# A change to a kernel

A Trainium2 kernel in raw Bass. Each change is traced through the code before it is run; then its result is given, and at the end why.

## The inputs

From the reference program:

~~~python
D_MODEL = 1024
BATCH = 1
SEQ = 512
DEPTH = 1
DEC_BATCH = 1
DEC_SEQ = 64
PAST_LEN = 128
CHUNK = 64
H_M = 4
HD_M = 128
D_M = H_M * HD_M
CONV_W = 4
H_FOX = 8
HD_FOX = 64
D_FOX = H_FOX * HD_FOX
FOX_BLOCK = 128
H_MEM = 4
HD_MEM = 128
D_MEM = H_MEM * HD_MEM
N_MEM = 256
N_BRANCH = 3
SPLIT_SIZES = (D_M, D_M, D_M, D_M, H_M, H_M, D_FOX, D_FOX, D_FOX, H_FOX, D_MEM, N_BRANCH * D_MODEL)
N_IN = 4 * D_M + 2 * H_M + 3 * D_FOX + H_FOX + D_MEM + N_BRANCH * D_MODEL
PEER_HEADS = 8
PEER_DQ = 256
N_KEYS = 128
N_EXPERTS = N_KEYS * N_KEYS
PEER_TOPK = 16
PEER_BLOCK = 256
EPS = 1e-6
kernel_name = 'hybrid_mlstm_fox_peer_stream'
~~~

The reference program's inputs, by name, type and shape:

~~~text
x_prompt: float32 [1, 512, 1024]
x_sample: float32 [1, 64, 1024]
mem_prompt: float32 [1, 256, 1024]
cache_fox_k: float32 [1, 1, 128, 8, 64]
cache_fox_v: float32 [1, 1, 128, 8, 64]
cache_fox_lf: float32 [1, 1, 128, 8]
state_mlstm_c: float32 [1, 1, 4, 128, 128]
state_mlstm_n: float32 [1, 1, 4, 128]
state_mlstm_m: float32 [1, 1, 4]
state_conv: float32 [1, 1, 3, 1024]
cache_mem_k: float32 [1, 1, 256, 4, 128]
cache_mem_v: float32 [1, 1, 256, 4, 128]
norm_mix: float32 [1, 1024]
w_in: float32 [1, 1024, 7184]
conv_w: float32 [1, 4, 1024]
conv_b: float32 [1, 1024]
b_m_i: float32 [1, 4]
b_m_f: float32 [1, 4]
norm_m_head: float32 [1, 512]
b_fox_f: float32 [1, 8]
norm_mem: float32 [1, 1024]
w_mem_kv: float32 [1, 1024, 1024]
w_up_m: float32 [1, 512, 1024]
w_up_f: float32 [1, 512, 1024]
w_up_c: float32 [1, 512, 1024]
w_out: float32 [1, 1024, 1024]
norm_ffn: float32 [1, 1024]
peer_wq: float32 [1, 1024, 2048]
peer_keys: float32 [1, 8, 2, 128, 128]
peer_u: float32 [1, 16384, 1024]
peer_v: float32 [1, 16384, 1024]
norm_final: float32 [1024]
~~~

## The kernel

This version passes the check below. Parts that the changes do not touch are left out, as marked.

~~~python
from contextlib import ExitStack
import concourse.bass as bass
from concourse import mybir
F32 = mybir.dt.float32
BF16 = mybir.dt.bfloat16
U32 = mybir.dt.uint32
ALU = mybir.AluOpType
ACT = mybir.ActivationFunctionType
AX = mybir.AxisListType
P = 128
D = 1024
KT = D // P
TP, TS = 512, 64
T = TP + TS
HALF = T // 2
NTT = 5
NMEM = 256
PAST = 128
HM, HF, HC = 4, 8, 4
FD = 64
NB = 3
EPS = 1e-6
NPH = 8
NKEY = 128
TOPK = 16
NHC = NPH * 2
NCH = 128
# ... lines 28 to 48 stand in the diff
NBLK = T // TBLK
GT = 4
BODY = RING
# ... lines 52 to 56 left out
N_MD, N_MA = 13, 13
def attention_items():
    items = [("fox", 2 * hp + hh, qi) for hp in range(HF // 2) for qi in range(NTT) for hh in range(2)]
    return items + [("mem", h, qi) for h in range(HC) for qi in range(NTT)]
def out_slot(kind, h):
    return h // 2 if kind == "fox" else 4 + h
def columns(kind, qi):
    if kind == "mem":
        return NMEM
    return (qi + 1) * P if qi < 4 else PAST + TS
def scale_of(kind):
    return FD ** -0.5 if kind == "fox" else 128 ** -0.5
# ... lines 69 to 74 stand in the diff
        BASE = (nc.sbuf_base + 63) // 64 * 64
        used = [BASE]
        def place(name, offset, shape, dt):
            return nc.alloc_sbuf_tensor_at(name, shape, dt, offset=offset)
# ... lines 79 to 86 left out
        def sem(name):
            return ctx.enter_context(nc.semaphore(name))
        ps = ctx.enter_context(nc.psum_tensor("ps", [P, 8, 512], F32))
        xT = sb("xT", [P, KT, T], F32)
        act_hi = sb("act_hi", [P, KT, T], BF16)
        act_lo = sb("act_lo", [P, KT, T], BF16)
        raw = sb("raw", [P, RAW, 1024], F32)
        w_hi = sb("w_hi", [P, RING, 1024], BF16)
        w_lo = sb("w_lo", [P, RING, 1024], BF16)
        par = sb("par", [P, N_PAR], F32)
        ones = sb("ones", [P, P], F32)
        ident = sb("ident", [P, P], F32)
# ... lines 99 to 102 left out
        epsb = sb("epsb", [P, 1], F32)
        oneb = sb("oneb", [P, 1], F32)
        ARENA = used[0]
        proj = place("proj", ARENA, [P, 24, T], F32)
        proj_b = place("proj_b", ARENA, [P, 24, 2, T], BF16)
# ... lines 108 to 114 left out
        mv = sb("mv", [P, NTT, 512], F32)
        fv = sb("fv", [P, NTT, 512], F32)
        qz = place("qz", V0, [P, 2, 2, T], F32)
        mg_hi = place("mg_hi", V0, [P, KT, T], BF16)
        mg_lo = place("mg_lo", V0 + KT * T * 2, [P, KT, T], BF16)
# ... lines 120 to 125 left out
        kpast = sb("kpast", [P, HF // 2, PAST], F32)
        vpast = sb("vpast", [P, 512], F32)
        W0 = used[0]
        wk = sb("wk", [P, 5, T], F32)
        R0 = used[0]
        lsig = sb("lsig", [40, T], F32)
        m_row = sb("m_row", [4, T], F32)
        nM = sb("nM", [4, T], F32)
# ... lines 134 to 139 stand in the diff
        sm = sb("sm", [P, 2, TS], F32)
        ws = sb("ws", [P, 8], F32)
        c0 = sb("c0", [P, HM, P], F32)
        n0 = sb("n0", [P, HM], F32)
        m0b = sb("m0b", [P, HM], F32)
        m0 = sb("m0", [4, 1], F32)
        xs = place("xs", W0 + 2 * T * 4, [P, KT, 3 + TS], F32)
        assert used[0] <= nc.sbuf_usable_end, used[0] - nc.sbuf_usable_end
        S = place("S", ARENA, [P, NTT, NHC, NKEY], F32)
# ... lines 149 to 180 left out
        Hb = sb("Hb", [P, 2, GRP, T], F32)
        wb = sb("wb", [P, 2, T], F32)
        fin_sq = sb("fin_sq", [P, KT, T], F32)
# ... lines 184 to 189 stand in the diff
        keys_in = sem("keys_in")
        consts, filled = sem("consts"), sem("filled")
        n_sq, n_ssq, n_rms, n_inv = sem("n_sq"), sem("n_ssq"), sem("n_rms"), sem("n_inv")
        n_scaled, n_hi, n_lo = sem("n_scaled"), sem("n_hi"), sem("n_lo")
        t_evac, nat_evac = sem("t_evac"), sem("nat_evac")
        row_dve, row_act, c_turned, cS_ready = sem("row_dve"), sem("row_act"), sem("c_turned"), sem("cS_ready")
        xs_ready, conv_step, conv_y, conv_done = sem("xs_ready"), sem("conv_step"), sem("conv_y"), sem("conv_done")
        early_out, late_out, conv_out = sem("early_out"), sem("late_out"), sem("conv_out")
        m_bc, m_s, m_arg, m_exp, m_mask = sem("m_bc"), sem("m_s"), sem("m_arg"), sem("m_exp"), sem("m_mask")
        m_sw, m_acc, m_act, m_dve, m_ssq = sem("m_sw"), sem("m_acc"), sem("m_act"), sem("m_dve"), sem("m_ssq")
        m_kt, m_st = sem("m_kt"), sem("m_st")
        q_apart, cum_zero = sem("q_apart"), sem("cum_zero")
# ... lines 202 to 209 stand in the diff
        b_col, b_hot, b_prod, b_evac, b_written = (
            sem("b_col"), sem("b_hot"), sem("b_prod"), sem("b_evac"), [sem("b_written0"), sem("b_written1")])
        h_written = [sem("h_written0"), sem("h_written1")]
        gh_in = [sem("gh_in0"), sem("gh_in1")]
        gelu_done, w_mul, w_hi_done, w_lo_done = sem("gelu_done"), sem("w_mul"), sem("w_hi_done"), sem("w_lo_done")
        v_ready, acc_done = sem("v_ready"), sem("acc_done")
        y_out = sem("y_out")
        items = attention_items()
# ... lines 218 to 297 left out
        def _(act):
# ... lines 299 to 324 left out
            def high_half(n, k, load_count=None):
                act.wait_ge(raw_loaded[k % RAW], load_count)
                act.activation(w_hi[:, k % RING, :], raw[:, k % RAW, :], ACT.Copy).then_inc(hi_ready, 1)
            def high_unit(n):
                if n >= RING:
                    act.wait_ge(unit_used, n - RING + 1)
                high_half(n, n, 16 * (n // RAW + 1))
# ... lines 332 to 342 left out
            root(1, wk[:, 1, :].rearrange("p (a b) -> p a b", a=2), ps[:, 0:2, 0:HALF])
            for n in range(RAW, RING):
                high_unit(n)
            high(1, mix_h, act_hi)
# ... lines 347 to 383 stand in the diff
            act.dma_start(o["m_p"], m_row[:, TP - 1:TP]).then_inc(late_out, 16)
# ... lines 385 to 390 stand in the diff
                    rows = P if j < 4 else TS
                    act.wait_ge(m_arg, q + 1)
                    buf = wk[0:rows, j % 2, 0:n]
                    act.activation(buf, buf, ACT.Exp).then_inc(m_exp, 1)
                    if j == 0:
                        act.wait_ge(m_bc, h + 1)
                        act.activation(sm[:, 0, :], ps[:, 3, 0:TS], ACT.Exp, bias=m0b[:, h:h + 1]).then_inc(m_act, 1)
                        act.activation(wk[:, 2, 0:TP], ps[:, 4, :], ACT.Exp, scale=-1.0).then_inc(m_act, 1)
                        act.activation(wk[:, 2, TP:T], ps[:, 3, TS:2 * TS], ACT.Exp, scale=-1.0).then_inc(m_act, 1)
                        act.wait_ge(m_dve, N_MD * h + 1)
# ... lines 401 to 422 stand in the diff
                act.wait_ge(a_tr, i + 1)
                if i >= 2:
                    act.wait_ge(a_pv, i - 1)
                dst = wk[:, 2 + i % 2, 0:512]
                if qi < 4:
                    act.activation(dst[:, 0:nb * P], ps[:, 2 + i % 2, 0:nb * P], ACT.Copy).then_inc(a_pt, 1)
                elif kind == "mem":
                    act.activation(dst.rearrange("p (b t) -> p b t", b=4)[:, 0:2, 0:TS],
                                   ps[:, 2 + i % 2, :].rearrange("p (b t) -> p b t", b=4)[:, 0:2, 0:TS],
                                   ACT.Copy).then_inc(a_pt, 1)
                else:
                    act.activation(dst[:, 0:TS], ps[:, 2 + i % 2, 0:TS], ACT.Copy)
                    act.activation(dst[0:TS, P:P + TS], ps[0:TS, 2 + i % 2, P:P + TS], ACT.Copy).then_inc(a_pt, 1)
            def out_high(i):
                kind, h, qi = items[i]
# ... lines 438 to 446 stand in the diff
                act.wait_ge(a_neg, i + 1)
                if i >= 2:
                    act.wait_ge(a_tr, i - 1)
                act.activation(wk[0:n, i % 2, 0:cols], ps[0:n, i % 2, 0:cols], ACT.Exp,
                               bias=st[0:n, i % 2, 0:1], scale=scale_of(kind),
# ... lines 452 to 491 stand in the diff
            act.dma_start(keys[:, :, :], a["keysT"]).then_inc(keys_in, 16)
            root(2, wk[:, 1, :].rearrange("p (a b) -> p a b", a=2), ps[:, 4:6, 0:HALF])
            high(2, proj[:, 8:8 + KT, :], act_hi)
            for q in range(NHC):
                n = U_WQ + q
                act.wait_ge(unit_used, n + 1)
# ... lines 498 to 573 left out
        def _(dve):
            def norm(i, x, col, rs, h, hi, lo):
# ... lines 576 to 578 left out
                for k in range(KT + 1):
                    if k < KT:
                        dve.scalar_tensor_tensor(out=h[:, k, :], in0=x[:, k, :], scalar=par[:, col + k:col + k + 1],
                                                 in1=rs, op0=ALU.mult, op1=ALU.mult).then_inc(n_scaled, 1)
                    if k and hi is not None:
                        dve.wait_ge(n_hi, KT * i + k)
                        dve.tensor_tensor(lo[:, k - 1, :], h[:, k - 1, :], hi[:, k - 1, :], ALU.subtract).then_inc(n_lo, 1)
            dve.wait_ge(par_in, 16)
            norm(0, mem_x, C_MEM, wk[:, 0, 0:NMEM], mem_h, mem_hi, mem_lo)
            norm(1, xT, C_MIX, wk[:, 1, :], mix_h, act_hi, act_lo)
# ... lines 589 to 599 stand in the diff
            dve.wait_ge(xs_ready, 1)
            step = 0
            for c in range(KT):
                y = wk[:, 3 + c % 2, :]
                w = [par[:, C_CW + 8 * j + c:C_CW + 8 * j + c + 1] for j in range(4)]
                if c >= 2:
                    dve.wait_ge(conv_done, c - 1)
                dve.tensor_scalar(y, proj[:, c, :], w[3], par[:, C_CB + c:C_CB + c + 1], ALU.mult,
                                  ALU.add).then_inc(conv_step, 1)
                step += 1
                for j in range(1, 4):
# ... lines 611 to 613 left out
                    last = dve.scalar_tensor_tensor(out=y[:, TP:T], in0=xs[:, c, 3 - j:3 - j + TS], scalar=w[3 - j],
# ... lines 615 to 623 left out
            two = lambda x: x.rearrange("p (a b) -> p a b", a=2)
# ... lines 625 to 651 left out
            for h in range(HM):
# ... lines 653 to 665 left out
                def weigh(j):
# ... lines 667 to 669 left out
                    buf = wk[0:rows, j % 2, :]
# ... lines 671 to 678 left out
                dve.wait_ge(m_act, N_MA * h + 1)
                dve.tensor_tensor(sm[:, 1, :], sm[:, 0, :], proj[:, MQ + h, TP:T], ALU.mult).then_inc(m_dve, 1)
# ... lines 681 to 683 left out
                        argument(j + 2)
                dve.wait_ge(m_act, N_MA * h + 8)
                dve.tensor_tensor(wk[:, 3, :], wk[:, 3, :], wk[:, 2, :], ALU.max).then_inc(m_dve, 1)
# ... lines 687 to 694 stand in the diff
                dve.scalar_tensor_tensor(out=wk[:, 4, :], in0=wk[:, 4, :], scalar=par[:, C_HEAD + h:C_HEAD + h + 1],
                                         in1=wk[:, 2, :], op0=ALU.mult, op1=ALU.mult).then_inc(m_dve, 1)
                dve.wait_ge(m_dve, md + 8)
                dve.wait_ge(m_act, N_MA * h + 12)
# ... lines 699 to 707 stand in the diff
                dve.tensor_tensor(proj_b[:, MO + h, 1, :], wk[:, 4, :], proj_b[:, MO + h, 0, :],
                                  ALU.subtract).then_inc(m_dve, 1)
                dve.wait_ge(m_st, h + 1)
                dve.tensor_copy(proj[:, MQ + h, 0:P + 1], ps[:, 2, 0:P + 1]).then_inc(m_dve, 1)
                dve.scalar_tensor_tensor(out=proj[:, MQ + h, 256:256 + P], in0=c0[:, h, :], scalar=ws[:, 5:6],
                                         in1=ps[:, 2, 256:256 + P], op0=ALU.mult, op1=ALU.add)
                dve.scalar_tensor_tensor(out=proj[:, MQ + h, 384:385], in0=n0[:, h:h + 1], scalar=ws[:, 5:6],
                                         in1=ps[:, 2, 384:385], op0=ALU.mult, op1=ALU.add).then_inc(m_dve, 1)
            def maxima(i):
                kind, h, qi = items[i]
                n, cols = P if qi < 4 else TS, columns(kind, qi)
# ... lines 719 to 721 left out
                dve.reduce_max(st[0:n, i % 2, 3:4], ps[0:n, i % 2, 0:cols], AX.X).then_inc(a_max, 1)
                dve.wait_ge(a_max, i + 1)
                dve.tensor_scalar(st[0:n, i % 2, 0:1], st[0:n, i % 2, 3:4], -scale_of(kind), None,
                                  ALU.mult).then_inc(a_neg, 1)
            def out_low(i):
                kind, h, qi = items[i]
# ... lines 728 to 737 stand in the diff
                    last = dve.tensor_copy(qz[rows, hp % 2, hh, :], proj[rows, FQ + hp, :])
                last.then_inc(q_apart, 1)
            dve.memset(qz[FD:P, :, 0, :], 0.0)
# ... lines 741 to 744 left out
            for i in range(len(items)):
                kind, h, qi = items[i]
                n, cols = P if qi < 4 else TS, columns(kind, qi)
# ... lines 748 to 754 left out
                dve.tensor_scalar(wk[0:n, i % 2, 0:cols], wk[0:n, i % 2, 0:cols], st[0:n, i % 2, 2:3], None,
                                  ALU.mult).then_inc(a_norm, 1)
                if i >= 2:
                    out_low(i - 2)
            out_low(len(items) - 2)
# ... lines 760 to 784 stand in the diff
                                  ALU.add).then_inc(x2_ready, 1)
            dve.wait_ge(x2_ready, KT)
            norm(2, xT, C_FFN, wk[:, 1, :], proj[:, 8:8 + KT, :], act_hi, act_lo)
# ... lines 788 to 917 left out
        def _(pe):
# ... lines 919 to 925 left out
            def tile(slot, rhs_hi, rhs_lo, bank, kts=KT, width=P, c0_=0, n=HALF, halves=2, ready=None):
                for k in range(kts):
                    if ready is not None:
                        pe.wait_ge(n_lo, ready + k + 1)
                    col = k * width + c0_
                    for w, x in ((w_hi, rhs_hi), (w_hi, rhs_lo), (w_lo, rhs_hi)):
                        for half in range(halves):
                            last = pe.matmul(ps[:, bank + half, 0:n], w[:, slot, col:col + P],
                                             x(k)[:, half * n:(half + 1) * n],
                                             start=(k == 0 and w is w_hi and x is rhs_hi),
                                             stop=(k == kts - 1 and w is w_lo))
                return last
            def natural(first, u, hi, lo, frames, banks):
                n = first + u
                pe.wait_ge(lo_ready, n + 1)
                for (f0, nf), bank in zip(frames, banks):
                    for k2 in range(2):
                        k = 2 * u + k2
                        for x, w in ((hi, w_hi), (lo, w_hi), (hi, w_lo)):
                            last = pe.matmul(ps[0:nf, bank, :], x[:, k, f0:f0 + nf],
# ... lines 946 to 948 left out
            a_hi, a_lo = (lambda k: act_hi[:, k, :]), (lambda k: act_lo[:, k, :])
            pe.wait_ge(consts, 8)
            sums(0, mem_sq, [ps[:, 4, 0:NMEM]], NMEM)
            sums(1, mix_sq, [ps[:, 0, 0:HALF], ps[:, 1, 0:HALF]], HALF)
            pe.wait_ge(n_rms, 2)
            for q in range(N_MEMK):
                pe.wait_ge(lo_ready, q + 1)
                if q >= 2:
                    pe.wait_ge(t_evac, q - 1)
                tile(q % RING, lambda k: mem_hi[:, k, :], lambda k: mem_lo[:, k, :], 2 * (q % 2), n=NMEM,
                     halves=1, ready=None if q else 0).then_inc(unit_used, 1)
# ... lines 960 to 982 stand in the diff
            last.then_inc(c_turned, 1)
            pe.wait_ge(row_dve, 16)
            pe.wait_ge(cS_ready, 2)
            pe.wait_ge(conv_done, KT)
            pe.wait_ge(small_in, 9 * 16)
            for h in range(HM):
                pick = ident[0:4, h:h + 1].broadcast_to((4, P))
                qT, kT = proj[:, MQ + h, :], proj[:, MK + h, :]
# ... lines 991 to 996 left out
                def scores(j):
# ... lines 998 to 1000 left out
                    if j < 4:
                        pe.matmul(ps[:, j % 2, 0:TP - P * j], kT[:, P * j:P * (j + 1)], qT[:, P * j:TP],
# ... lines 1003 to 1033 stand in the diff
                        pe.matmul(ps[:, 2, col:col + (P if col == 0 else 1)], wk[:, 0, P * j:P * (j + 1)], rhs(j),
                                  start=(j == 0), stop=(j == 3))
                pe.matmul(ps[:, 2, 256:256 + P], wk[0:TS, 1, 0:P], mv[0:TS, 4, P * h:P * (h + 1)], start=True, stop=True)
                pe.matmul(ps[:, 2, 384:385], wk[0:TS, 1, 0:P], ones[0:TS, 0:1], start=True, stop=True).then_inc(m_st, 1)
            def att_scores(i):
                kind, h, qi = items[i]
                n, cols = P if qi < 4 else TS, columns(kind, qi)
                out = ps[0:n, i % 2, 0:cols]
# ... lines 1042 to 1060 left out
            def att_values(i):
                kind, h, qi = items[i]
                n, cols = P if qi < 4 else TS, columns(kind, qi)
# ... lines 1064 to 1067 left out
                for b, (s0, ns) in enumerate(blocks):
                    last = pe.transpose(ps[0:ns, 2 + i % 2, b * P:b * P + n], wk[0:n, i % 2, s0:s0 + ns], ident[0:n, 0:n])
                last.then_inc(a_tr, 1)
            def att_out(i):
                kind, h, qi = items[i]
                n, cols = P if qi < 4 else TS, columns(kind, qi)
# ... lines 1074 to 1080 left out
                for b, (s0, ns) in enumerate(blocks):
                    if kind == "mem":
                        v = (mvN if qi < 4 else vc)[:, b, P * h:P * (h + 1)]
                    elif qi < 4:
                        v = fv[:, b, FD * h:FD * (h + 1)]
                    else:
                        v = vpast[:, FD * h:FD * (h + 1)] if b == 0 else fv[0:TS, 4, FD * h:FD * (h + 1)]
                    last = pe.matmul(ps[r0:r0 + rows, 4 + x % 2, 0:n], v, wk[0:ns, 2 + i % 2, b * P:b * P + n],
                                     start=(b == 0), stop=(b == len(blocks) - 1))
# ... lines 1090 to 1124 stand in the diff
                if j >= 2:
                    pe.wait_ge(x2_ready, j - 1)
                tile(n % RING, lambda k: mg_hi[:, k, :], lambda k: mg_lo[:, k, :], 2 * (j % 2)).then_inc(unit_used, 1)
            sums(2, proj[:, 0:KT, :], [ps[:, 4, 0:HALF], ps[:, 5, 0:HALF]], HALF)
            def key_scores(q):
# ... lines 1130 to 1132 left out
                for t in range(NTT):
                    n = P if t < 4 else TS
                    bank, col = (4 + 2 * (q % 2), t * P) if t < 4 else (5 + 2 * (q % 2), 0)
                    last = pe.matmul(ps[0:n, bank, col:col + NKEY], qr[:, q % 2, t * P:t * P + n], keys[:, q, :],
# ... lines 1137 to 1225 left out
def kernel(**x):
# ... lines 1227 to 1234 left out
    def tiles(w, width=P):
        k, c = w.shape
        return w.reshape(k // P, P, c // width, width).transpose(2, 1, 0, 3).reshape(c // width, P, -1)
    def pairs(w):
        return w.reshape(4, 2, P, 512).transpose(0, 2, 1, 3).reshape(4, P, 1024)
    w_in = x["w_in"][0]
    bounds = np.cumsum([0, 512, 512, 512, 512, HM, HM, 512, 512, 512, HF, 512, NB * D])
    mq, mk, mv, mo, mi, mf, fq, fk, fv, ff, cq, gates = [w_in[:, s:e] for s, e in zip(bounds[:-1], bounds[1:])]
    small = np.zeros((D, P), f32)
    small[:, 0:HM], small[:, 32:32 + HF], small[:, 64:64 + HM] = mf, ff, mi
# ... lines 1245 to 1258 stand in the diff
    for col, name in ((C_MIX, "norm_mix"), (C_FFN, "norm_ffn"), (C_FIN, "norm_final"), (C_MEM, "norm_mem")):
        par[:, col:col + KT] = channels(x[name].reshape(-1))
    par[:, C_HEAD:C_HEAD + HM] = channels(x["norm_m_head"][0])
    par[:, C_CW:C_CW + 32] = x["conv_w"][0].reshape(4, KT, P).transpose(2, 0, 1).reshape(P, 32)
    par[:, C_CB:C_CB + KT] = channels(x["conv_b"][0])
    par[0:HM, C_ZB], par[32:32 + HF, C_ZB], par[64:64 + HM, C_IB] = x["b_m_f"][0], x["b_fox_f"][0], x["b_m_i"][0]
# ... lines 1265 to 1292 left out
    y, fk = rows(r["y"]), rows(r["fk"])
# ... lines 1294 to 1307 left out
    return tuple(np.ascontiguousarray(v) for v in out)
~~~

## The check

Each version is built for the chip and then run in the instruction-level simulator with its race detector on. The run must end, and the outputs must be finite and agree with the reference within bounds. A version can fail by a data race, a semaphore race, a deadlock, NaN or inf, wrong values, a read of memory that it has not written, or a refusal by the build. The simulator fills memory that was never written with NaN and refuses most reads of bytes that still belong to an earlier tile. The race detector takes semaphore waits and drains, with what follows from them, as order. Queue order serves between TensorE's matmuls and transposes, except in the row-tile case below; on another engine it does not order a compute instruction's write after an earlier compute instruction's read, whatever the distance. It also counts as data races, when nothing orders them, two engines on one PSUM bank and 32-partition quadrant, reads included; two matmuls from different row tiles of one tiling mode into one bank and quadrant; and two Pool instructions in which different Q7 cores both read or both write the same 16 partitions, the cores being counted from each operand's start partition. A wait on an engine's compute instruction covers its earlier compute instructions. Most reads of SBUF or PSUM bytes last written under another tensor's name are refused, padding included.

## Change 1, to the kernel above

~~~diff
--- before.py
+++ after.py
@@ -28,21 +28,27 @@
 GRP = 4
 NG = NCH // GRP
 SQRT_HM = 128 ** -0.5
-N_MEMK, N_MEMV, N_T, N_MV, N_FV, N_SMALL = 4, 4, 24, 4, 4, 1
+N_MEMK, N_MEMV, N_T, N_SMALL, N_MV, N_FV = 4, 4, 8, 1, 4, 4
 U_MEMV = N_MEMK
 U_T = U_MEMV + N_MEMV
-U_MV = U_T + N_T
+U_SMALL = U_T + N_T
+U_MV = U_SMALL + N_SMALL
 U_FV = U_MV + N_MV
-U_SMALL = U_FV + N_FV
-U_MERGE = U_SMALL + N_SMALL
+U_FILL = U_FV + N_FV
 N_JP = 4
-N_PER_JP = NB + 2 * NB
-U_OUT = U_MERGE + N_JP * N_PER_JP
+N_PROJ, N_GATE = 16, N_JP * 2 * NB
+U_MERGE = U_FILL + N_PROJ + N_GATE
+U_OUT = U_MERGE + N_JP * NB
 U_WQ = U_OUT + KT
 U_PEER = U_WQ + NHC
 U_V = U_PEER + NCH
 RAW, RING = 4, 8
 MQ, MK, FQ, FK, CQ, MO = 0, 4, 8, 12, 16, 20
+FILL_SLOTS = [MO + k for k in range(4)] + [FQ + k for k in range(12)]
+PRE_TILES = 4
+PIECE = 8
+H_PIECES = (N_PROJ - PRE_TILES) * 6 // HM
+GATE_SLOTS = 8
 C_MIX, C_FFN, C_FIN, C_MEM, C_HEAD, C_CW, C_CB, C_ZB, C_IB = 0, 8, 16, 24, 32, 36, 68, 76, 77
 N_PAR = 78
 TBLK = 96
@@ -69,6 +75,15 @@
 def out_index(i):
     nf = HF * NTT
     return i // 2 if i < nf else nf // 2 + i - nf
+def gate_pieces(i):
+    n, total = (HF + HC) * NTT, 6 * N_GATE
+    return range(6 * N_PROJ + total * i // n, 6 * N_PROJ + total * (i + 1) // n)
+def gate_halves(i):
+    return [p // 3 for p in gate_pieces(i) if p % 3 == 2]
+def acc_slot(j):
+    return CQ + j % 4
+def merged_count(j):
+    return 4 * (j // 2) + 3 + j % 2
 def program(nc, a, o):
     ctx = ExitStack()
     with ctx:
@@ -134,6 +149,7 @@
         cum = sb("cum", [P, 704], F32)
         c_row = sb("c_row", [4, T], F32)
         cS = sb("cS", [P, NTT, HM], F32)
+        stage = place("stage", R0, [P, 2, T], F32)
         zrow = place("zrow", W0, [40, T], F32)
         trow = place("trow", W0 + 2304, [40, T], F32)
         st = sb("st", [P, 2, 4], F32)
@@ -184,6 +200,7 @@
         fin_y = sb("fin_y", [P, KT, T], F32)
         gd = nc.dram_tensor("gd", (NBLK, P, NCH, TBLK), F32, kind="Internal").ap()
         hd = nc.dram_tensor("hd", (NCH, P, T), F32, kind="Internal").ap()
+        gz = nc.dram_tensor("gz", (N_GATE, P, T), F32, kind="Internal").ap()
         raw_loaded = [sem(f"raw_loaded{i}") for i in range(RAW)]
         hi_ready, lo_ready, unit_used = sem("hi_ready"), sem("lo_ready"), sem("unit_used")
         mem_in, x_in, par_in, small_in, cw_in = sem("mem_in"), sem("x_in"), sem("par_in"), sem("small_in"), sem("cw_in")
@@ -202,8 +219,11 @@
         a_sc, a_max, a_neg, a_exp = sem("a_sc"), sem("a_max"), sem("a_neg"), sem("a_exp")
         a_rcp, a_norm, a_tr, a_pt = sem("a_rcp"), sem("a_norm"), sem("a_tr"), sem("a_pt")
         a_pv, a_oh, a_ol = sem("a_pv"), sem("a_oh"), sem("a_ol")
-        g_ready, g_evac, g_prod, g_acc, g_mhi, g_mlo = (
-            sem("g_ready"), sem("g_evac"), sem("g_prod"), sem("g_acc"), sem("g_mhi"), sem("g_mlo"))
+        g_ready, g_sig, g_prod, g_acc, g_mhi, g_mlo = (
+            sem("g_ready"), sem("g_sig"), sem("g_prod"), sem("g_acc"), sem("g_mhi"), sem("g_mlo"))
+        fill_half, fill_evac = sem("fill_half"), sem("fill_evac")
+        gate_out = [sem("gate_out0"), sem("gate_out1")]
+        gate_in = [sem(f"gate_in{i}") for i in range(GATE_SLOTS)]
         x2_ready = sem("x2_ready")
         q_evac, s_ready, s_evac = sem("q_evac"), sem("s_ready"), sem("s_evac")
         tk, tk_exp, tk_turned, soft, paired = sem("tk"), sem("tk_exp"), sem("tk_turned"), sem("soft"), sem("paired")
@@ -347,37 +367,60 @@
             for n in range(RING, RING + U_T):
                 high_unit(n)
             act.activation(mvN[:, :, :], ps[:, 4:6, :], ACT.Copy).then_inc(nat_evac, 1)
-            with act.Fori(0, N_T // RING) as i:
-                for k in range(RING):
-                    act.wait_ge(unit_used, i * RING + U_T + k + 1)
-                    high_half(None, U_T + k, i * 32 + 16 * ((U_T + RING + k) // RAW + 1))
+            for n in range(U_T, U_T + N_T):
+                high_unit(n + RING)
             act.wait_ge(t_evac, N_MEMK + N_T)
             act.dma_start(o["conv_p"], proj[:, 0:KT, TP - 3:TP]).then_inc(conv_out, 16)
             act.dma_start(o["conv_s"], proj[:, 0:KT, T - 3:T]).then_inc(conv_out, 16)
-            act.dma_start(o["fk"], proj[:, FK:FK + 4, :]).then_inc(early_out, 16)
             act.dma_start(o["memk"], mkT[:, :, :]).then_inc(early_out, 16)
             act.wait_ge(nat_evac, 1)
             act.dma_start(o["memv"], mvN[:, :, :]).then_inc(early_out, 16)
-            for first, buf in ((U_MV, mv), (U_FV, fv)):
+            high_unit(U_SMALL + RING)
+            def silu(c):
+                act.wait_ge(conv_y, c + 1)
+                act.activation(proj[:, c, :], wk[:, 3 + c % 2, :], ACT.Silu).then_inc(conv_done, 1)
+            for first, buf, convs in ((U_MV, mv, range(0, 4)), (U_FV, fv, range(4, 7))):
                 for n in range(first, first + 4):
                     high_unit(n + RING)
-                if buf is fv:
-                    act.wait_ge(conv_out, 2 * 16)
-                    for c in range(KT):
-                        act.wait_ge(conv_y, c + 1)
-                        act.activation(proj[:, c, :], wk[:, 3 + c % 2, :], ACT.Silu).then_inc(conv_done, 1)
+                act.wait_ge(conv_out, 2 * 16)
+                for c in convs:
+                    silu(c)
                 act.activation(buf[:, 0:4, :], ps[:, 4:8, :], ACT.Copy).then_inc(nat_evac, 1)
                 act.activation(buf[0:TS, 4, :], ps[0:TS, 2 if buf is mv else 3, :], ACT.Copy).then_inc(nat_evac, 1)
-            high_unit(U_SMALL + RING)
+            silu(7)
             act.wait_ge(nat_evac, 5)
             act.dma_start(o["fv_p"], fv[:, 0:4, :]).then_inc(early_out, 16)
             act.dma_start(o["fv_s"], fv[0:TS, 4, :]).then_inc(early_out, 16)
+            def fill_out(f):
+                t, half = f // 2, f % 2
+                if half:
+                    act.wait_ge(unit_used, U_FILL + t + 1)
+                else:
+                    act.wait_ge(fill_half, t + 1)
+                cols = slice(half * HALF, (half + 1) * HALF)
+                g = t - N_PROJ
+                if g < 0:
+                    dst = proj[:, FILL_SLOTS[t], cols]
+                else:
+                    dst = stage[:, g % 2, cols]
+                    if g == 0 and not half:
+                        act.wait_ge(late_out, 6 * 16)
+                    if g >= 2 and not half:
+                        act.wait_ge(gate_out[g % 2], g // 2 * 16)
+                act.activation(dst, ps[:, 6 + half, 0:HALF], ACT.Copy).then_inc(fill_evac, 1)
+                if half:
+                    if g >= 0:
+                        act.wait_ge(fill_evac, f + 1)
+                        act.dma_start(gz[g], stage[:, g % 2, :]).then_inc(gate_out[g % 2], 16)
+                    high_unit(U_FILL + t + RING)
             act.wait_ge(row_dve, 2)
             act.activation(trow[:, :], zrow[:, :], ACT.Abs).then_inc(row_act, 1)
             act.wait_ge(row_act, 1)
             act.activation(trow[:, :], trow[:, :], ACT.Exp, scale=-1.0).then_inc(row_act, 1)
             act.wait_ge(row_act, 2)
             act.activation(trow[:, :], trow[:, :], ACT.Ln, bias=oneb[0:40, 0:1]).then_inc(row_act, 1)
+            for f in range(2 * PRE_TILES):
+                fill_out(f)
             act.wait_ge(row_dve, 16)
             act.dma_start(o["lf_p"], lsig[32:40, 0:TP]).then_inc(late_out, 16)
             act.dma_start(o["lf_s"], lsig[32:40, TP:T]).then_inc(late_out, 16)
@@ -385,6 +428,7 @@
             act.dma_start(o["m_s"], m_row[:, T - 1:T]).then_inc(late_out, 16)
             act.wait_ge(small_in, 9 * 16)
             for h in range(HM):
+                f0 = 2 * PRE_TILES + h * (H_PIECES // 3)
                 for j in range(5):
                     q = 5 * h + j
                     n = TP - P * j if j < 4 else TS
@@ -401,22 +445,28 @@
                         act.activation(ws[:, 0:4], cS[:, 0:4, h], ACT.Exp, bias=ws[:, 6:7]).then_inc(m_act, 1)
                         act.activation(ws[0:TS, 4:5], cS[0:TS, 4, h:h + 1], ACT.Exp, bias=ws[0:TS, 7:8]).then_inc(m_act, 1)
                         act.activation(ws[:, 5:6], m0b[:, h:h + 1], ACT.Exp, bias=ws[:, 7:8]).then_inc(m_act, 1)
+                        fill_out(f0)
+                    if j in (2, 3):
+                        fill_out(f0 + j - 1)
                 act.wait_ge(m_acc, 5 * h + 5)
-                act.activation(wk[:, 3, 0:TP], ps[:, 6, :], ACT.Abs).then_inc(m_act, 1)
-                act.activation(wk[:, 3, TP:T], ps[:, 7, TS:2 * TS], ACT.Abs).then_inc(m_act, 1)
+                act.activation(wk[:, 3, 0:TP], ps[:, 5, :], ACT.Abs).then_inc(m_act, 1)
+                act.activation(wk[:, 3, TP:T], ps[:, 3, 320:320 + TS], ACT.Abs).then_inc(m_act, 1)
+                fill_out(f0 + 3)
                 act.wait_ge(m_dve, N_MD * h + 6)
                 act.activation(wk[:, 2, :], wk[:, 4, :], ACT.Square).then_inc(m_act, 1)
+                fill_out(f0 + 4)
                 act.wait_ge(m_ssq, h + 1)
                 act.activation(wk[:, 2, 0:TP], ps[:, 0, :], ACT.Sqrt, bias=epsb[:, 0:1], scale=1.0 / P).then_inc(m_act, 1)
-                act.activation(wk[:, 2, TP:T], ps[:, 1, 0:TS], ACT.Sqrt, bias=epsb[:, 0:1], scale=1.0 / P).then_inc(m_act, 1)
+                act.activation(wk[:, 2, TP:T], ps[:, 3, 384:384 + TS], ACT.Sqrt, bias=epsb[:, 0:1], scale=1.0 / P).then_inc(m_act, 1)
                 act.activation(wk[:, 3, :], proj[:, MO + h, :], ACT.Sigmoid).then_inc(m_act, 1)
                 act.wait_ge(m_dve, N_MD * h + 9)
                 act.activation(proj_b[:, MO + h, 0, :], wk[:, 4, :], ACT.Copy).then_inc(m_act, 1)
+                fill_out(f0 + 5)
             act.wait_ge(m_dve, N_MD * HM)
             act.dma_start(o["cn_p"], proj[:, 0:HM, 0:P + 1]).then_inc(late_out, 16)
             act.dma_start(o["cn_s"], proj[:, 0:HM, 256:256 + P + 1]).then_inc(late_out, 16)
-            act.wait_ge(late_out, 6 * 16)
-            act.wait_ge(early_out, 5 * 16)
+            act.wait_ge(fill_evac, 2 * N_PROJ)
+            act.dma_start(o["fk"], proj[:, FK:FK + 4, :]).then_inc(early_out, 16)
             def copy_turned(i):
                 kind, h, qi = items[i]
                 nb = (qi + 1 if qi < 4 else 2) if kind == "fox" else 2
@@ -438,9 +488,13 @@
                 if kind == "fox" and h % 2 == 0:
                     return
                 slot, n = out_slot(kind, h), P if qi < 4 else TS
+                if i == 1:
+                    act.wait_ge(late_out, 6 * 16)
                 act.wait_ge(a_pv, i + 1)
                 act.activation(proj_b[:, slot, 0, qi * P:qi * P + n], ps[:, 4 + out_index(i) % 2, 0:n],
                                ACT.Copy).then_inc(a_oh, 1)
+            def load_gate(r):
+                act.dma_start(proj[:, FQ + r % GATE_SLOTS, :], gz[r]).then_inc(gate_in[r % GATE_SLOTS], 16)
             for i in range(len(items)):
                 kind, h, qi = items[i]
                 n, cols = P if qi < 4 else TS, columns(kind, qi)
@@ -452,40 +506,41 @@
                                accum_out=st[0:n, i % 2, 1:2]).then_inc(a_exp, 1)
                 if i >= 1:
                     copy_turned(i - 1)
+                    for f in gate_halves(i - 1):
+                        fill_out(f)
                 if i >= 2:
                     out_high(i - 2)
+                if i == HF * NTT + 6:
+                    act.wait_ge(early_out, 5 * 16)
+                    act.wait_ge(a_pv, HF * NTT)
+                    for b in range(2):
+                        act.wait_ge(gate_out[b], GATE_SLOTS // 2 * 16)
+                    for r in range(GATE_SLOTS):
+                        load_gate(r)
             copy_turned(len(items) - 1)
+            for f in gate_halves(len(items) - 1):
+                fill_out(f)
             out_high(len(items) - 2)
             out_high(len(items) - 1)
-            for jp in range(N_JP):
-                for u in range(N_PER_JP):
-                    n = U_MERGE + jp * N_PER_JP + u
-                    if u < NB:
-                        for j2 in range(2):
-                            r = jp * 12 + 2 * u + j2
-                            if j2:
-                                act.wait_ge(unit_used, n + 1)
-                            else:
-                                act.wait_ge(g_ready, jp * NB + u + 1)
-                            if jp:
-                                act.wait_ge(g_prod, 6 * (jp - 1) + 3 * j2 + u + 1)
-                            act.activation(proj[:, 8 + 2 * u + j2, :].rearrange("p (a b) -> p a b", a=2),
-                                           ps[:, 2 * (r % 2):2 * (r % 2) + 2, 0:HALF], ACT.Copy).then_inc(g_evac, 1)
-                    else:
-                        r = jp * 12 + 6 + (u - NB)
-                        m = jp * 6 + (u - NB)
-                        act.wait_ge(unit_used, n + 1)
-                        if m >= 2:
-                            act.wait_ge(g_prod, m - 1)
-                        act.activation(proj[:, 14 + m % 2, :].rearrange("p (a b) -> p a b", a=2),
-                                       ps[:, 2 * (r % 2):2 * (r % 2) + 2, 0:HALF], ACT.Sigmoid).then_inc(g_evac, 1)
-                    high_unit(n + RING)
-                    if u >= NB and (u - NB) % NB == 0 and jp * 2 + (u - NB) // NB > 0:
-                        j = jp * 2 + (u - NB) // NB - 1
-                        act.wait_ge(g_acc, 2 * (j + 1))
-                        act.activation(mg_hi[:, j, :], proj[:, 16 + j % 2, :], ACT.Copy).then_inc(g_mhi, 1)
-            act.wait_ge(g_acc, 2 * KT)
-            act.activation(mg_hi[:, KT - 1, :], proj[:, 16 + (KT - 1) % 2, :], ACT.Copy).then_inc(g_mhi, 1)
+            for b in range(2):
+                act.wait_ge(gate_out[b], N_GATE // 2 * 16)
+            def merged_high(j):
+                act.wait_ge(g_acc, merged_count(j))
+                act.activation(mg_hi[:, j, :], proj[:, acc_slot(j), :], ACT.Copy).then_inc(g_mhi, 1)
+            for r in range(N_GATE):
+                gate = proj[:, FQ + r % GATE_SLOTS, :]
+                act.wait_ge(gate_in[r % GATE_SLOTS], 16 * (r // GATE_SLOTS + 1))
+                act.activation(gate, gate, ACT.Sigmoid).then_inc(g_sig, 1)
+                if r >= 2 and r + GATE_SLOTS - 2 < N_GATE:
+                    act.wait_ge(g_prod, r - 1)
+                    load_gate(r + GATE_SLOTS - 2)
+                if r % 2:
+                    high_unit(U_MERGE + r // 2 + RING)
+                if r % 6 == 1 and r > 6:
+                    for j2 in range(2):
+                        merged_high((r // 6 - 1) * 2 + j2)
+            for j in range(KT - 2, KT):
+                merged_high(j)
             for n in range(U_OUT, U_WQ):
                 high_unit(n + RING)
             square(xT, proj[:, 0:KT, :], lambda k: (x2_ready, k + 1))
@@ -589,11 +644,10 @@
             for q in range(N_MEMK):
                 dve.wait_ge(unit_used, q + 1)
                 dve.tensor_copy(mkT[:, q, :], ps[:, 2 * (q % 2), 0:NMEM]).then_inc(t_evac, 1)
-            with dve.Fori(0, N_T // RING) as i:
-                for k in range(RING):
-                    dve.wait_ge(unit_used, i * RING + U_T + k + 1)
-                    dve.tensor_copy(proj[:, bass.ds(i * RING + k, 1), :].rearrange("p o (a b) -> p (o a) b", a=2),
-                                    ps[:, 2 * (k % 2):2 * (k % 2) + 2, 0:HALF]).then_inc(t_evac, 1)
+            for k in range(N_T):
+                dve.wait_ge(unit_used, U_T + k + 1)
+                dve.tensor_copy(proj[:, k, :].rearrange("p (a b) -> p a b", a=2),
+                                ps[:, 2 * (k % 2):2 * (k % 2) + 2, 0:HALF]).then_inc(t_evac, 1)
             dve.wait_ge(t_evac, N_MEMK + N_T)
             dve.wait_ge(cw_in, 16)
             dve.tensor_copy(xs[:, :, 3:3 + TS], proj[:, 0:KT, TP:T]).then_inc(xs_ready, 1)
@@ -687,8 +741,8 @@
                 dve.wait_ge(m_dve, md + 3)
                 dve.reciprocal(wk[:, 3, :], wk[:, 3, :]).then_inc(m_dve, 1)
                 dve.wait_ge(m_dve, md + 4)
-                dve.tensor_tensor(wk[:, 4, 0:TP], ps[:, 5, :], wk[:, 3, 0:TP], ALU.mult).then_inc(m_dve, 1)
-                dve.tensor_tensor(wk[:, 4, TP:T], ps[:, 7, 0:TS], wk[:, 3, TP:T], ALU.mult).then_inc(m_dve, 1)
+                dve.tensor_tensor(wk[:, 4, 0:TP], ps[:, 4, :], wk[:, 3, 0:TP], ALU.mult).then_inc(m_dve, 1)
+                dve.tensor_tensor(wk[:, 4, TP:T], ps[:, 3, 256:256 + TS], wk[:, 3, TP:T], ALU.mult).then_inc(m_dve, 1)
                 dve.wait_ge(m_act, N_MA * h + 11)
                 dve.reciprocal(wk[:, 2, :], wk[:, 2, :]).then_inc(m_dve, 1)
                 dve.wait_ge(m_dve, md + 7)
@@ -699,9 +753,9 @@
                 dve.tensor_tensor(wk[:, 4, :], wk[:, 4, :], wk[:, 3, :], ALU.mult).then_inc(m_dve, 1)
                 dve.wait_ge(m_kt, h + 1)
                 for j in range(4):
-                    dve.tensor_scalar(wk[:, 0, j * P:(j + 1) * P], ps[:, 4, j * P:(j + 1) * P], ws[:, j:j + 1], SQRT_HM,
+                    dve.tensor_scalar(wk[:, 0, j * P:(j + 1) * P], ps[:, 1, j * P:(j + 1) * P], ws[:, j:j + 1], SQRT_HM,
                                       ALU.mult, ALU.mult)
-                dve.tensor_scalar(wk[0:TS, 1, 0:P], ps[0:TS, 3, 128:256], ws[0:TS, 4:5], SQRT_HM, ALU.mult,
+                dve.tensor_scalar(wk[0:TS, 1, 0:P], ps[0:TS, 2, 0:P], ws[0:TS, 4:5], SQRT_HM, ALU.mult,
                                   ALU.mult).then_inc(m_dve, 1)
                 dve.wait_ge(m_act, N_MA * h + 13)
                 dve.wait_ge(m_dve, md + 9)
@@ -728,10 +782,12 @@
                 if kind == "fox" and h % 2 == 0:
                     return
                 slot, n, x = out_slot(kind, h), P if qi < 4 else TS, out_index(i)
+                if i == 1:
+                    dve.wait_ge(late_out, 6 * 16)
                 dve.wait_ge(a_oh, x + 1)
                 dve.tensor_tensor(proj_b[:, slot, 1, qi * P:qi * P + n], ps[:, 4 + x % 2, 0:n],
                                   proj_b[:, slot, 0, qi * P:qi * P + n], ALU.subtract).then_inc(a_ol, 1)
-            dve.wait_ge(late_out, 6 * 16)
+            dve.wait_ge(fill_evac, 2 * N_PROJ)
             def queries_apart(hp):
                 for hh in range(2):
                     rows = slice(FD * hh, FD * hh + FD)
@@ -760,25 +816,29 @@
             out_low(len(items) - 1)
             def merged_low(j):
                 dve.wait_ge(g_mhi, j + 1)
-                dve.tensor_tensor(mg_lo[:, j, :], proj[:, 16 + j % 2, :], mg_hi[:, j, :], ALU.subtract).then_inc(g_mlo, 1)
-            for j in range(KT):
-                jp, j2 = j // 2, j % 2
-                acc = proj[:, 16 + j % 2, :]
-                for b in range(NB):
-                    m = 3 * j + b
-                    if b == 0 and j >= 2:
-                        dve.wait_ge(g_mlo, j - 1)
+                dve.tensor_tensor(mg_lo[:, j, :], proj[:, acc_slot(j), :], mg_hi[:, j, :], ALU.subtract).then_inc(g_mlo, 1)
+            for r in range(N_GATE):
+                jp, b, j2 = r // 6, r % 6 // 2, r % 2
+                gate = proj[:, FQ + r % GATE_SLOTS, :]
+                acc = proj[:, acc_slot(2 * jp + j2), :]
+                if b == 0 and jp >= 2:
+                    dve.wait_ge(g_mlo, 2 * (jp - 2) + j2 + 1)
+                dve.wait_ge(g_sig, r + 1)
+                if j2:
+                    dve.wait_ge(unit_used, U_MERGE + r // 2 + 1)
+                else:
+                    dve.wait_ge(g_ready, r // 2 + 1)
+                dve.tensor_tensor(two((gate if b else acc)), ps[:, 2 * (r % 4):2 * (r % 4) + 2, 0:HALF], two(gate),
+                                  ALU.mult).then_inc(g_prod, 1)
+                if b:
+                    dve.wait_ge(g_prod, r + 1)
                     if b == 2:
-                        dve.wait_ge(g_acc, 2 * j + 1)
-                    dve.wait_ge(g_evac, jp * 12 + 6 + 3 * j2 + b + 1)
-                    dst = acc if b == 0 else proj[:, 17 + b, :]
-                    dve.tensor_tensor(dst, proj[:, 14 + m % 2, :], proj[:, 8 + 2 * b + j2, :], ALU.mult).then_inc(g_prod, 1)
-                    if b:
-                        dve.wait_ge(g_prod, m + 1)
-                        dve.tensor_tensor(acc, acc, dst, ALU.add).then_inc(g_acc, 1)
-                if j:
-                    merged_low(j - 1)
-            merged_low(KT - 1)
+                        dve.wait_ge(g_acc, 4 * jp + j2 + 1)
+                    dve.tensor_tensor(acc, acc, gate, ALU.add).then_inc(g_acc, 1)
+                if b == 1 and jp:
+                    merged_low(2 * (jp - 1) + j2)
+            for j in range(KT - 2, KT):
+                merged_low(j)
             for j in range(KT):
                 dve.wait_ge(unit_used, U_OUT + j + 1)
                 dve.tensor_tensor(two(xT[:, j, :]), ps[:, 2 * (j % 2):2 * (j % 2) + 2, 0:HALF], two(xT[:, j, :]),
@@ -960,23 +1020,38 @@
             for u in range(N_MEMV):
                 natural(U_MEMV, u, mem_hi, mem_lo, [(0, P), (P, P)], [4, 5])
             pe.wait_ge(n_lo, 2 * KT)
-            with pe.Fori(0, N_T // RING) as i:
-                for k in range(RING):
-                    pe.wait_ge(lo_ready, i * RING + U_T + k + 1)
-                    pe.wait_ge(t_evac, i * RING + N_MEMK + k - 1)
-                    tile((U_T + k) % RING, a_hi, a_lo, 2 * (k % 2)).then_inc(unit_used, 1)
+            for k in range(N_T):
+                pe.wait_ge(lo_ready, U_T + k + 1)
+                pe.wait_ge(t_evac, N_MEMK + k - 1)
+                tile((U_T + k) % RING, a_hi, a_lo, 2 * (k % 2)).then_inc(unit_used, 1)
+            pe.wait_ge(lo_ready, U_SMALL + 1)
+            pe.wait_ge(t_evac, N_MEMK + N_T)
+            tile(U_SMALL % RING, a_hi, a_lo, 0).then_inc(unit_used, 1)
             frames = [(t * P, P) for t in range(4)] + [(TP, TS)]
             pe.wait_ge(nat_evac, 1)
-            pe.wait_ge(t_evac, N_MEMK + N_T)
             for u in range(N_MV):
                 natural(U_MV, u, act_hi, act_lo, frames, [4, 5, 6, 7, 2])
             pe.wait_ge(nat_evac, 3)
             for u in range(N_FV):
                 natural(U_FV, u, act_hi, act_lo, frames, [4, 5, 6, 7, 3])
-            pe.wait_ge(lo_ready, U_SMALL + 1)
-            tile(U_SMALL % RING, a_hi, a_lo, 0).then_inc(unit_used, 1)
+            pe.wait_ge(nat_evac, 5)
+            def fill(p):
+                f, part = p // 3, p % 3
+                n, half = U_FILL + f // 2, f % 2
+                if part == 0:
+                    pe.wait_ge(lo_ready, n + 1)
+                    if f >= 2:
+                        pe.wait_ge(fill_evac, f - 1)
+                for m in range(part * PIECE, (part + 1) * PIECE):
+                    k = m // 3
+                    w, x = ((w_hi, act_hi), (w_hi, act_lo), (w_lo, act_hi))[m % 3]
+                    last = pe.matmul(ps[:, 6 + half, 0:HALF], w[:, n % RING, k * P:(k + 1) * P],
+                                     x[:, k, half * HALF:(half + 1) * HALF], start=(m == 0), stop=(m == 3 * KT - 1))
+                if part == 2:
+                    last.then_inc(unit_used if half else fill_half, 1)
+            for p in range(6 * PRE_TILES):
+                fill(p)
             pe.wait_ge(row_dve, 8)
-            pe.wait_ge(nat_evac, 5)
             for t in range(NTT):
                 n = P if t < 4 else TS
                 last = pe.transpose(ps[0:n, 2, 4 * t:4 * t + 4], c_row[:, t * P:t * P + n], ident[0:4, 0:4])
@@ -1003,31 +1078,40 @@
                                   start=True, stop=True).then_inc(m_s, 1)
                     else:
                         pe.matmul(ps[0:TS, 0, 0:TS], kT[:, TP:T], qT[:, TP:T], start=True, stop=True).then_inc(m_s, 1)
+                p0 = 6 * PRE_TILES + h * H_PIECES
                 scores(0)
                 scores(1)
+                for p in range(3):
+                    fill(p0 + p)
+                pe.wait_ge(m_act, N_MA * h + 3)
                 for j in range(5):
                     pe.wait_ge(m_sw, 5 * h + j + 1)
                     if j < 4:
                         sw = wk[:, j % 2, 0:TP - P * j]
-                        pe.matmul(ps[:, 5, P * j:TP], mv[:, j, P * h:P * (h + 1)], sw, start=(j == 0), stop=(j == 3))
-                        pe.matmul(ps[:, 6, P * j:TP], ones[:, :], sw, start=(j == 0), stop=(j == 3)).then_inc(m_acc, 1)
+                        pe.matmul(ps[:, 4, P * j:TP], mv[:, j, P * h:P * (h + 1)], sw, start=(j == 0), stop=(j == 3))
+                        pe.matmul(ps[:, 5, P * j:TP], ones[:, :], sw, start=(j == 0), stop=(j == 3)).then_inc(m_acc, 1)
                     else:
                         sw = wk[0:TS, 0, 0:TS]
                         pe.wait_ge(m_dve, N_MD * h + 2)
-                        pe.matmul(ps[:, 7, 0:TS], mv[0:TS, 4, P * h:P * (h + 1)], sw, start=True, stop=False)
-                        pe.matmul(ps[:, 7, 0:TS], c0[:, h, :], sm[:, 1, :], start=False, stop=True)
-                        pe.matmul(ps[:, 7, TS:2 * TS], ones[0:TS, :], sw, start=True, stop=False)
-                        pe.matmul(ps[:, 7, TS:2 * TS], n0[:, h:h + 1].broadcast_to((P, P)), sm[:, 1, :], start=False,
+                        pe.matmul(ps[:, 3, 256:256 + TS], mv[0:TS, 4, P * h:P * (h + 1)], sw, start=True, stop=False)
+                        pe.matmul(ps[:, 3, 256:256 + TS], c0[:, h, :], sm[:, 1, :], start=False, stop=True)
+                        pe.matmul(ps[:, 3, 320:320 + TS], ones[0:TS, :], sw, start=True, stop=False)
+                        pe.matmul(ps[:, 3, 320:320 + TS], n0[:, h:h + 1].broadcast_to((P, P)), sm[:, 1, :], start=False,
                                   stop=True).then_inc(m_acc, 1)
                     if j + 2 < 5:
                         scores(j + 2)
-                pe.wait_ge(m_act, N_MA * h + 3)
+                    for p in range(2):
+                        fill(p0 + 3 + 2 * j + p)
                 for j in range(4):
-                    pe.transpose(ps[:, 4, P * j:P * (j + 1)], kT[:, P * j:P * (j + 1)], ident[:, :])
-                pe.transpose(ps[0:TS, 3, 128:256], kT[:, TP:T], ident[:, :]).then_inc(m_kt, 1)
+                    pe.transpose(ps[:, 1, P * j:P * (j + 1)], kT[:, P * j:P * (j + 1)], ident[:, :])
+                pe.transpose(ps[0:TS, 2, 0:P], kT[:, TP:T], ident[:, :]).then_inc(m_kt, 1)
+                for p in range(13, 16):
+                    fill(p0 + p)
                 pe.wait_ge(m_act, N_MA * h + 9)
                 pe.matmul(ps[:, 0, :], ones[:, :], wk[:, 2, 0:TP], start=True, stop=True)
-                pe.matmul(ps[:, 1, 0:TS], ones[:, :], wk[:, 2, TP:T], start=True, stop=True).then_inc(m_ssq, 1)
+                pe.matmul(ps[:, 3, 384:384 + TS], ones[:, :], wk[:, 2, TP:T], start=True, stop=True).then_inc(m_ssq, 1)
+                for p in range(16, H_PIECES):
+                    fill(p0 + p)
                 pe.wait_ge(m_dve, N_MD * h + 10)
                 for col, rhs in ((0, lambda j: mv[:, j, P * h:P * (h + 1)]), (P, lambda j: ones[:, 0:1])):
                     for j in range(4):
@@ -1090,35 +1174,34 @@
                 last.then_inc(a_pv, 1)
             pe.wait_ge(m_dve, N_MD * HM)
             pe.wait_ge(m_act, N_MA * HM)
+            pe.wait_ge(fill_evac, 2 * N_PROJ)
             att_scores(0)
             for i in range(len(items)):
                 if i + 1 < len(items):
                     att_scores(i + 1)
+                pieces = list(gate_pieces(i))
+                fill(pieces[0])
                 att_values(i)
+                for p in pieces[1:]:
+                    fill(p)
                 if i >= 1:
                     att_out(i - 1)
             att_out(len(items) - 1)
             branch_slot = [MO, 0, 4]
             pe.wait_ge(a_ol, HF * NTT // 2 + HC * NTT)
-            for jp in range(N_JP):
-                for u in range(N_PER_JP):
-                    n = U_MERGE + jp * N_PER_JP + u
-                    pe.wait_ge(lo_ready, n + 1)
-                    if u < NB:
-                        s0 = branch_slot[u]
-                        for j2 in range(2):
-                            r = jp * 12 + 2 * u + j2
-                            if r >= 2:
-                                pe.wait_ge(g_evac, r - 1)
-                            last = tile(n % RING, lambda k: proj_b[:, s0 + k, 0, :], lambda k: proj_b[:, s0 + k, 1, :],
-                                        2 * (r % 2), kts=4, width=2 * P, c0_=j2 * P)
-                            last.then_inc(unit_used if j2 else g_ready, 1)
-                    else:
-                        r = jp * 12 + 6 + (u - NB)
-                        pe.wait_ge(g_evac, r - 1)
-                        tile(n % RING, a_hi, a_lo, 2 * (r % 2)).then_inc(unit_used, 1)
+            pe.wait_ge(fill_evac, 2 * (N_PROJ + N_GATE))
+            for u in range(N_JP * NB):
+                n, s0 = U_MERGE + u, branch_slot[u % NB]
+                pe.wait_ge(lo_ready, n + 1)
+                for j2 in range(2):
+                    r = 2 * u + j2
+                    if r >= 4:
+                        pe.wait_ge(g_prod, r - 3)
+                    last = tile(n % RING, lambda k: proj_b[:, s0 + k, 0, :], lambda k: proj_b[:, s0 + k, 1, :],
+                                2 * (r % 4), kts=4, width=2 * P, c0_=j2 * P)
+                    last.then_inc(unit_used if j2 else g_ready, 1)
             pe.wait_ge(g_mlo, KT)
-            pe.wait_ge(g_evac, 12 * N_JP)
+            pe.wait_ge(g_prod, N_GATE)
             for j in range(KT):
                 n = U_OUT + j
                 pe.wait_ge(lo_ready, n + 1)
@@ -1245,14 +1328,14 @@
     memkv = x["w_mem_kv"][0]
     gate_units = tiles(gates)
     up_units = [tiles(x[n][0], 2 * P) for n in ("w_up_m", "w_up_f", "w_up_c")]
-    merge = []
+    merge, gate_order = [], []
     for jp in range(N_JP):
         merge += [up_units[b][jp] for b in range(NB)]
-        merge += [gate_units[b * KT + 2 * jp + j2] for j2 in range(2) for b in range(NB)]
+        gate_order += [gate_units[b * KT + 2 * jp + j2] for b in range(NB) for j2 in range(2)]
     units = np.concatenate([
         tiles(memkv[:, :512]), pairs(memkv[:, 512:]),
-        tiles(np.concatenate([mq, mk, fq, fk, cq, mo], axis=1)), pairs(mv), pairs(fv), tiles(small),
-        np.stack(merge), tiles(x["w_out"][0]), tiles(x["peer_wq"][0]),
+        tiles(np.concatenate([mq, mk], axis=1)), tiles(small), pairs(mv), pairs(fv),
+        tiles(np.concatenate([mo, fq, fk, cq], axis=1)), np.stack(gate_order), np.stack(merge), tiles(x["w_out"][0]), tiles(x["peer_wq"][0]),
     ])
     assert units.shape == (U_PEER, P, 1024)
     par = np.zeros((P, N_PAR), f32)
~~~

### Trace

1. Hunks in order.
- Constants: units reordered; N_T 24 to 8; U_SMALL 16, U_MV 17, U_FV 21, U_FILL 25, U_MERGE 65, U_OUT 77, U_WQ 85. Helpers `gate_pieces`, `gate_halves`, `acc_slot`, `merged_count`.
- Memory: `stage` at R0 over `lsig`/`m_row`; DRAM `gz`. Semaphores `g_sig`, `fill_half`, `fill_evac`, `gate_out[2]`, `gate_in[8]`.
- ACT: loop unrolled, SiLU moved, `fill_out`, mLSTM reads moved to banks 5 and 3, `load_gate`, new merge loop.
- DVE: 8 evacuations, mLSTM reads from banks 4, 3, 1, 2, new merge with slots 8..15 and 16..19.
- PE: `fill` into banks 6/7, mLSTM banks moved, gate pieces in attention, merge over 4 bank pairs.
- Host: unit order.

2. Unit numbering. Do ACT's `high_unit` calls miss any unit? 8..15; then 16..23; `U_SMALL + RING` = 24; mv/fv 25..32; fills 25+t+8 = 33..72; merge 73..84; out 85..92. The sequence is unbroken, and the total stays 101 (25+40+12+8+16). The host packs gates as jp, b, j2, which is r = 6jp+2b+j2. This holds.

3. Pre-fills. PE runs pieces 0..23 (f = 0..7) after `nat_evac` 5. f=2 rewrites bank 6 after `pe.wait_ge(fill_evac, f - 1)` = 1, so f=0 is evacuated. f=7 waits for 6. ACT's even halves wait on `fill_half`, odd ones on `unit_used`. Is `MO+h` safely read by the Sigmoid on ACT? Tile 3 is f=6,7; PE's f=9 waits for `fill_evac` 8, and ACT waits on that fill's `unit_used`, so the write is ordered before the h=3 read. For h=0 the f=3 fill gives the same chain.

4. Small tile. It uses banks 0/1 right after the 8 tiles. The natural products use 4..7, 2, 3; banks 0/1 are next written in mLSTM, after `row_dve` 16. The DVE read of the small tile is in omitted lines; the printed waits leave it room.

5. mLSTM fills, h=0: f0=8, pieces 24..41. Halves end at local pieces 2, 5, 8, 11, 14, 17. ACT takes f0 at j=0, and PE issued pieces 0..2 before `pe.wait_ge(m_act, N_MA * h + 3)`. Piece 9 (j=3) needs `fill_evac` f0+2, given at ACT's j=2 from piece 5 of PE's j=1. Piece 12 needs f0+3, given at ACT's j=3. Piece 15 needs f0+4, given after the Abs pair. No cycle shows. The last head has f0=26 and ends at f=31, so 32 halves.

6. mLSTM banks. Bank 4 numerators start after `m_act` 3, when ACT has read it. Bank 3 columns 256.. are written at j=4 after `m_sw` 5h+5. Do its two groups break each other? The first finishes before the second's `start=True`; only bits are cleared, which the Trainium skill (PSUM page) confines to bits, not data. Do ACT and DVE meet in bank 3? DVE waits for `m_act` +8 (both Abs) before its product. The ssq write waits for +9, whose Square waited for `m_dve` +6. Transposes in banks 1 and 2 follow `m_sw` for all five; state products in bank 2 wait for `m_dve` +10, after DVE's last read. The next head's broadcast waits are omitted, so nothing is charged there.

7. Attention fills. 144 pieces over 60 items: i=0 has 96, 97; i=1 has 98, 99; i=59 ends at 239. f=32 finishes with piece 98, and ACT takes it at i=2. Does stage slot 0 overwrite `lsig` while it is being stored? `late_out` 96 covers all six DMAs. Slot reuse at g=2 waits for `gate_out[0]` 16, so one store is in flight per semaphore. A fill starting f needs f-2, whose last piece lies four back, in item i-1 at the latest or already evacuable; ACT handles it after exp(i), whose scores are already issued. This runs.

8. Preload at i=46. `early_out` 80 includes the moved `fk` DMA; `a_pv` 40 covers fox reads of slots 8..15. Is g=7 already issued? Its last piece is 143, the offset-47 piece, in item 19. The waits for 64 are met. Gates 0..7 load into slots 8..15.

9. Merge, ring reuse. ACT, after Sigmoid r:
`act.wait_ge(g_prod, r - 1)` then `load_gate(r + GATE_SLOTS - 2)`.
At r=2: load 8 goes to ring slot 0, after `g_prod` 1. Gate 0 has b=0; DVE writes the product to `acc` and never reads that gate again. Clean.
At r=4: load 10 goes to ring slot 2 (10 % 8), after `g_prod` 3, i.e. products 0, 1, 2. Gate 2 has b=1. For it DVE writes the product into the gate slot with `.then_inc(g_prod, 1)`, and afterwards runs `dve.tensor_tensor(acc, acc, gate, ALU.add).then_inc(g_acc, 1)`, which reads the same slot. Does the wait cover this add? `g_prod` 3 is raised by the product in front of the add, and a wait covers earlier instructions only.

10. Could another wait close it? Before r=4's load ACT has waited on `gate_in` (DMA), `g_prod` 1 and 2, and at r=1, 3 on `unit_used` U_MERGE+1, +2. PE's u=0, 1 tiles (r=0..3) carry no `g_prod` wait. The first `g_acc` wait is in `merged_high` at `r % 6 == 1 and r > 6`, so r=7. Nothing orders the add of gate 2 (`g_acc` 1) before the DMA of `gz[10]` into `proj[:, 10, :]`. The same at r=5 (gate 3), and at a middle trip r=10: load 16 to slot 0, after `g_prod` 9, while gate 8 (b=1) is still to be added. At the last, r=17: load 23 to slot 7, gate 15 with b=1, likewise.

11. Remaining merge. PSUM pair r%4 is reused after `g_prod` r-3, correct, since the add reads no PSUM. `merged_count`: j=0 gives 3 and j=1 gives 4, matching the add order 0,1,0,1. `acc` reuse at jp=2 waits for `g_mlo` 1. These hold, and no deadlock appears: load 8 needs only product 0.

12. Weighing. Apart from what steps 4 and 6 leave to omitted lines, earlier phases close on printed waits. The gate ring lets a DMA overwrite a product slot while DVE's add may still be reading it; the missing order is there on every schedule, whatever the timing makes of the values. The forecast is a data race on `proj` slot 10, between `load_gate(10)` and the add for gate 2.

Verdict before the run: it fails with a data race (chance of passing: 4 in 100).

### Result

The version failed with a data race.

~~~text
RaceCondition: Single-core race (core 0)
WRITE(proj_64) without proper synchronization with prior op READ(proj_64) which is DVE instruction #551, but this WRITE is only synchronized with DVE instructions through #550. The current op is SDMA packets on HWDGE queue of Activation (qActDynamicHW) engines 0,1,2,3,4,5,6,7,8,9,10,11,12,13,14,15 (#60 on engine 0).
Prior Instruction I-4481 : DVE TensorTensor wait:S[g_prod]>=3 out=[dt.float32@proj_64_set+9216:[[13824, 128], [1, 576]]] in=[dt.float32@proj_64_set+9216:[[13824, 128], [1, 576]], dt.float32@proj_64_set+5760:[[13824, 128], [1, 576]]] op=AluOpType.add  update:S[g_acc]++1
Current Instruction I-1683 : ACT DMACopy wait:S[g_prod]>=3 out=[dt.float32@proj_64_set+5760:[[13824, 128], [1, 576]]] in=[dt.float32@gz_set+737280:[[576, 128], [1, 576]]] queue=qActDynamicHW mode=Copy oob_is_err=True cce_op=AluOpType.bypass single_packet=False ant_dge_precooked=True  update:S[gate_in2]+=16
~~~

## Trying a fix

Steps 9 and 10 found it. The message's READ, DVE #551 waiting for g_prod 3 and raising g_acc, is the add of gate 2. The WRITE is ACT's load with update gate_in2, source offset 737280 = 10 * 128 * 576 of gz, hence gate 10, synchronized only through #550. A repair needs a g_acc count for gates having b above 0.

~~~diff
--- before.py
+++ after.py
@@ -534,4 +534,6 @@
                 if r >= 2 and r + GATE_SLOTS - 2 < N_GATE:
                     act.wait_ge(g_prod, r - 1)
+                    if (r - 2) % 6 > 1:
+                        act.wait_ge(g_acc, 4 * ((r - 2) // 6) + (r - 2) % 6 - 1)
                     load_gate(r + GATE_SLOTS - 2)
                 if r % 2:
~~~

Gate r - 2 is the slot's old tenant. Its add brings g_acc to 1, 2, 3, 4 within each group of six, so loads 10 to 13, 16 to 19, 22 and 23 follow their adds; the others need only the product. The risk is a cycle: the add of gate 5 precedes merged_low(0), and later ones need only merged_high calls already made, so none shows. A later hidden fault remains possible. Chance of passing: 88 in 100.

The patched version passed the check.

The patched version passed, so the added `g_acc` wait cures the fault; it was not run on a chip. For gates with b of 1 or 2 the kept `g_prod` wait is now implied by the later `g_acc` wait, and so adds no order. The try says that a repair needs a `g_acc` count; that is too strict. The product of gate r - 1 follows the add of gate r - 2 on DVE, so a wait for `g_prod` r, in place of r - 1, would cover the add as well. That form was not run.

## Why change 1 failed

The deciding rule is in the check: a wait on a compute instruction covers that instruction and the engine's earlier compute instructions, not the next one. A refill therefore has to be ordered after the last reader of its slot.

Before the change the product of such a gate went to `proj[:, 17 + b, :]`, a scratch slot that only DVE rewrote, and the merge loaded no gates by DMA.

A chip is exposed too: the Trainium skill's architecture page has the engines synchronise only through semaphores, so raw gate values could replace the product under the add. Whether timing hides it there was not tried.

The trace in hindsight. The forecast was right. Step 9 decided it, by separating the product that raises `g_prod` from the add that reads the slot afterwards, and step 10 ruled out the other printed waits; both hold. Step 4 rested on left-out lines for the DVE read of the small tile, and step 6 left the next head's broadcast waits open. The patched version, which adds only one wait to the ring, settles both as far as the check reaches, along with the deadlock doubts in steps 5 and 7.

To carry over. When a DMA ring refills a slot that an engine also uses as scratch, find the last instruction that reads the slot and check that the refill is ordered after it. A wait on that instruction or on a later compute instruction of the same engine does this; a wait on the product before it does not.
